# A change to a kernel

A Trainium2 kernel in raw Bass. Each change is traced through the code before it is run; then its result is given, and at the end why.

## The inputs

From the reference program:

~~~python
D_MODEL = 1024
BATCH = 1
SEQ = 256
DEPTH = 2
CHUNK = 64
N_MIXERS = 2
GLA_HEADS = 4
GLA_DK = D_MODEL // 2
GLA_DV = D_MODEL
GLA_DK_HEAD = GLA_DK // GLA_HEADS
GLA_DV_HEAD = GLA_DV // GLA_HEADS
GLA_GATE_RANK = 16
GLA_GATE_TAU = 16.0
GLA_IN_WIDTH = 2 * GLA_DK + 2 * GLA_DV + GLA_GATE_RANK
ATT_HEADS = 16
ATT_HEAD_DIM = D_MODEL // ATT_HEADS
LEFT_CHUNKS = 8
BAND = (LEFT_CHUNKS + 1) * CHUNK
MAX_REL = 128
N_REL = 2 * MAX_REL + 1
D_FF = 4 * D_MODEL
DEEPNORM_ALPHA = (2.0 * DEPTH) ** 0.25
DEEPNORM_BETA = (8.0 * DEPTH) ** -0.25
LN_EPS = 1e-5
RMS_EPS = 1e-6
NEG_INF = -1e30
N_GLA_LAYERS = (DEPTH + 1) // 2
N_ATT_LAYERS = DEPTH // 2
DEPTH_2 = 1
POOL_WIDTH = D_MODEL // 2
POOL_GROUPS = 4
POOL_GROUP_DIM = POOL_WIDTH // POOL_GROUPS
POOL_WINDOWS = (2, 4, 8, 16)
N_HEADS = 8
HEAD_DIM = 64
ATTN_WIDTH = N_HEADS * HEAD_DIM
ROT_DIM = HEAD_DIM // 4
ROPE_THETA = 500000.0
IDX_HEADS = 8
IDX_DIM = 64
TOPK_MAX = 256
Q_BLOCK = 128
N_BRANCH = 2
D_FF_2 = 2816
def setup_inputs(seed=0):
    out = dict(first_inputs(seed))
    for name, value in second_inputs(seed + 1).items():
        if name != "x":
            out[name + "_2"] = value
    return out
def setup_inputs(seed=0):
    import zlib
    import numpy as np
    out = dict(_drawn_inputs(seed))
    spreads = {}
    factors = {'gla_b_gk': 4.377,
     'gla_g_norm': 6.865,
     'att_b_in': 4.776,
     'att_rel_bias': 4.151,
     'conv_b_2': 4.264}
    for name, (base, spread) in spreads.items():
        noise = np.random.default_rng([zlib.crc32(name.encode()), seed]).standard_normal(out[name].shape)
        drawn = base * np.exp(spread * noise) if base else spread * noise
        out[name] = __import__('jax').numpy.asarray(drawn.astype(out[name].dtype))
    for name, factor in factors.items():
        out[name] = (out[name] * factor).astype(out[name].dtype)
    return out
~~~

## The kernel

This version passes the check below. Parts that the changes do not touch are left out, as marked.

~~~python
from contextlib import ExitStack
import numpy as np
import concourse.bass as bass
from concourse import mybir
F32 = mybir.dt.float32
F32R = mybir.dt.float32r
I32 = mybir.dt.int32
ACT = mybir.ActivationFunctionType
ALU = mybir.AluOpType
AX = mybir.AxisListType
P = 128
D = 1024
KT = D // P
S = 256
# ... lines 15 to 25 left out
TAKEN = -3e38
POOL_WINDOWS = (2, 4, 8, 16)
ATT2_H = 8
IDX_H = 8
# ... lines 30 to 33 left out
FT2 = D_FF2 // P
CW = 2048
N_RAW, N_SPLIT, N_ADA_RING = 3, 3, 4
ADA_COLS = 6 * D
# ... lines 38 to 43 stand in the diff
def chunk_sizes():
    full, out = CW, []
    out += [KT * P] + [full] * 16
    out += [full] * (2 * (D_FF // 256))
# ... lines 48 to 64 left out
W = {name: i for i, name in enumerate(USES)}
# ... lines 66 to 68 left out
VEC_PARTS = [("c", KT), ("b_ada", DEPTH * 48), ("ln_g", 4 * KT), ("ln_b", 4 * KT), ("b_gk", 4),
             ("g_norm", 8), ("att_b", 24), ("pool_scale", 4), ("norm_mix", 8), ("norm_ffn", 8),
             ("conv_b", 2 * FT2), ("conv_w", 3 * 2 * FT2), ("norm_final", 8)]
VEC = {}
_at = 0
for _name, _n in VEC_PARTS:
    VEC[_name] = _at
# ... lines 76 to 82 stand in the diff
        self.sem, self.n = sem, 0
    def of(self, ins):
        ins.then_inc(self.sem, 1)
        self.n += 1
        return self.n
def build(nc, weights, ada, vecs, x_in, x_rows, ln_rows, final_row, w_gk2, rel_bias, pool_w, rope, pool_count, out):
    with ExitStack() as ctx:
        def sb(name, shape, dt=F32):
            return ctx.enter_context(nc.sbuf_tensor(name, shape, dt))
        def sem(name):
            return ctx.enter_context(nc.semaphore(name))
# ... lines 94 to 104 left out
        ada_raw = [sb(f"ada_raw{i}", [P, CW]) for i in range(N_ADA_RING)]
        c_row = sb("c_row", [P, D])
# ... lines 107 to 111 left out
        act_hi = sb("act_hi", [P, KT, S], F32R)
        act_lo = sb("act_lo", [P, KT, S], F32R)
        vec = sb("vec", [P, N_VEC])
        mods.append(sb("mods1", [P, 48]))
        norm_scale = sb("norm_scale", [P, 2, KT])
# ... lines 117 to 145 left out
        ps = ctx.enter_context(nc.psum_tensor("ps", [P, 8, 512], F32))
        work = [ps[:, b, :] for b in range(2)]
        y_acc = ps[:, 2:6, :].rearrange("p a (b n) -> p (a b) n", b=2)
        def v_of(name, n=0):
            return vec[:, VEC[name] + n:VEC[name] + n + 1]
        def mod(layer, which, n=None):
            if n is None:
                return mods[layer][:, which * KT:(which + 1) * KT]
            return mods[layer][:, which * KT + n:which * KT + n + 1]
        def bank(w):
            return work[w % 2]
# ... lines 157 to 160 left out
        def turned_tile(at, t, k):
            if at in BY_HALF:
                return ps[:, TURN_BANKS[at][2 * t + k // 4], k % 4 * P:(k % 4 + 1) * P]
            return ps[:, TURN_BANKS[at][k // 2], k % 2 * S + t * P:k % 2 * S + (t + 1) * P]
        def turned_pair(at, k):
            return ps[:, TURN_BANKS[at][k // 2], k % 2 * S:(k % 2 + 1) * S]
# ... lines 167 to 267 left out
        MLPS = ((D_FF // 256, 2, J_MLP0, "up0_", 0), (D_FF // 256, 2, J_MLP1, "up1_", 16), (FT2, 1, J_CONV, "cv", 32))
        def up_chunk(m, i):
            n = MLPS[m][0]
            return MLPS[m][2] + (2 * n - 4 if i == n - 1 else max(2 * i - 1, 0))
        def up_use(m, i):
            return W[f"{MLPS[m][3]}{i}"]
# ... lines 274 to 277 left out
        u_summed, u_mods, q1_in, mods_in = (sem(n) for n in ("u_summed", "u_mods", "q1_in", "mods_in"))
# ... lines 279 to 287 left out
        lo_full = [sem(f"lo_full{i}") for i in range(N_SPLIT)]
        chunk_done = sem("chunk_done")
        bank_free = [sem(f"bank_free{i}") for i in range(2)]
        ada_used, gates_in, gates_out = sem("ada_used"), sem("gates_in"), sem("gates_out")
        consts_in, gla_consts_in, zeros_in = sem("consts_in"), sem("gla_consts_in"), sem("zeros_in")
        act_step, dve_step, pool_step = sem("act_step"), sem("dve_step"), sem("pool_step")
        scale_in, hi_in, cast_in, lo_in, x_in_place = (sem(n) for n in ("scale_in", "hi_in", "cast_in", "lo_in", "x_in_place"))
        c_exp, c_done, c_summed, c_row_in, y_bank, normed, act_normed, shift_in, x_turned, v_done, ss_in, var_in, row_pow, full_in = (
# ... lines 296 to 327 left out
        ROOT_AT, SHIFT_AT = (0, 2, 4, 6, 10, 12), (0, 2, 4)
        def y_ready(at, t, n):
            if t == n == 1:
                return chunk_done, TAILS[at][1] + 1
# ... lines 332 to 337 stand in the diff
            return act_normed, 3 * at + (3 if t else n + 1)
        def sync_program(e):
            e.dma_start(vec[:, :], vecs).then_inc(vec_in, 16)
            e.dma_start(dev[:, :, :], x_in).then_inc(x_arrived, 16)
            e.dma_start(g_w2[:, :], w_gk2).then_inc(w2_in, 16)
# ... lines 343 to 349 stand in the diff
                    e.wait_ge(lo_full[j % N_SPLIT], (j - N_RAW) // N_SPLIT + 1)
                e.dma_start(weight_raw[j % N_RAW][:, 0:size], weights[j, :, 0:size]).then_inc(raw_full[j % N_RAW], 16)
                if j == J_GLA + 5:
# ... lines 353 to 358 left out
        def tensor_program(e):
            def mm(o, a, b, start=False):
                return e.matmul(o, a, b, start=start, stop=False, skip_group_check=True)
# ... lines 362 to 364 left out
                def at(n, k):
                    c = slice(n * P, (n + 1) * P)
                    start = fresh and k == 0 and outs[n][1] not in [b for _, b in outs[:n]]
                    if token_major:
                        a, al, b, bl = m_hi[:, k, c], m_lo[:, k, c], wh[:, k, :], wl[:, k, :]
                        return outs[n][0], (a, b), (al, b), (a, bl), start
                    a, al, b, bl = wh[:, k, c], wl[:, k, c], m_hi[:, k, :], m_lo[:, k, :]
                    return outs[n][0], (a, b), (a, bl), (al, b), start
                return at
            def chunk(j, outs, m_hi, m_lo, nk=KT, wide=256, ready=None):
                at = products(j, outs, m_hi, m_lo, nk, wide, True, False)
                e.wait_ge(hi_full[j % N_SPLIT], j // N_SPLIT + 1)
                for n in range(len(outs)):
                    for k in range(nk):
                        o, one, two, _, start = at(n, k)
                        if ready and n == 0:
                            e.wait_ge(*ready(k))
                        mm(o, *one, start=start)
                        mm(o, *two)
                e.wait_ge(lo_full[j % N_SPLIT], j // N_SPLIT + 1)
                for n in range(len(outs)):
                    for k in range(nk):
# ... lines 387 to 406 stand in the diff
                ts, c = slice(t * P, (t + 1) * P), slice(n * HALF, (n + 1) * HALF)
                for k in range(nk):
                    b = w[:, k, c]
                    if lo and j in MOVED and k == nk - 1 and n == 1:
                        b = weight_lo[j % N_SPLIT][:, nk * D - HALF + ASIDE:nk * D + ASIDE]
                    last = mm(y_of(at, t, n), m_hi[:, k0 + k, ts], b, start=fresh and not lo and k == 0)
                    if not lo:
                        mm(y_of(at, t, n), m_lo[:, k0 + k, ts], w[:, k, c])
                return last
            def row_half(j, at, t, m_hi, m_lo, k0, nk, fresh):
                e.wait_ge(hi_full[j % N_SPLIT], j // N_SPLIT + 1)
                for n in range(2):
                    rows_of(j, at, t, n, m_hi, m_lo, k0, nk, fresh, False)
                e.wait_ge(lo_full[j % N_SPLIT], j // N_SPLIT + 1)
# ... lines 421 to 480 left out
            def v_half(j, t, w, ready=None, turn_at=None):
                ts = slice(t * P, (t + 1) * P)
                e.wait_ge(*emptied(w))
                for c in range(2):
# ... lines 485 to 487 left out
                    e.wait_ge(hi_full[(j + c) % N_SPLIT], (j + c) // N_SPLIT + 1)
                    for k in range(4):
                        if ready:
                            e.wait_ge(*ready(4 * c + k))
                        mm(bank(w), act_hi[:, 4 * c + k, ts], wh[:, k, :], start=(c == k == 0))
                        mm(bank(w), act_lo[:, 4 * c + k, ts], wh[:, k, :])
                    e.wait_ge(lo_full[(j + c) % N_SPLIT], (j + c) // N_SPLIT + 1)
                    for k in range(4):
                        last = mm(bank(w), act_hi[:, 4 * c + k, ts], wl[:, k, :])
                    if t:
                        last.then_inc(chunk_done, 1)
                if t == 0:
                    last.then_inc(v_done, 1)
            def keep_busy(use, n):
                e.wait_ge(*emptied(W[use]))
                for _ in range(n):
                    e.matmul(bank(W[use])[:, 0:P], ones_sq[:, :], ident[:, :], start=True, stop=True, skip_group_check=True)
            def mixer_values(j):
# ... lines 506 to 517 stand in the diff
                    for k in range(4):
                        last = mm(bank(W[f"mv{t}"]), act_hi[:, 4 * c + k, ts], ws[c][1][:, k, :])
                    return last
                e.wait_ge(*emptied(W["mv0"]))
# ... lines 522 to 533 stand in the diff
                return [(bank(w)[:, i * S:(i + 1) * S], w % 2) for i in range(n)]
            def y_tiles(first, n):
                return [(y_acc[:, first + i, :], 2 + (first + i) // 2) for i in range(n)]
            def project(j, w):
                e.wait_ge(*emptied(w))
                chunk(j, work_tiles(w), act_hi, act_lo)
            def first_mods(f):
                slot = f % N_ADA_RING
                raw = ada_raw[slot][:, 0:D].rearrange("p (k n) -> p k n", k=KT)
                e.wait_ge(ada_full[slot], 16 * (f // N_ADA_RING + 1))
                if f >= 2:
                    e.wait_ge(u_mods, f - 1)
                for k in range(KT):
                    last = mm(ps[:, 6 + f % 2, 0:P], raw[:, k, :], c_act[:, k:k + 1].broadcast_to([P, P]), start=(k == 0))
                last.then_inc(u_summed, 1)
            def first_chunk(j, outs, wide, tiles):
# ... lines 550 to 552 left out
                for k in tiles:
                    e.wait_ge(lo_in, LO_U + k + 1)
                    for n in range(len(outs)):
                        o, one, two, three, start = at(n, k)
# ... lines 557 to 566 left out
            for _ in range(U_BUSY):
                e.matmul(ps[:, 5, 0:P], ones_sq[:, :], ident[:, :], start=True, stop=True, skip_group_check=True)
            first = ((0, work_tiles(W["gk"], 1), P), (1, work_tiles(W["q0"]), 256),
                     (2, [(q1_ps[:, n, :], 4) for n in range(2)], 256))
            for f in range(4):
                first_mods(f)
            first_mods(4)
            first_chunk(*first[0], range(3))
# ... lines 575 to 584 stand in the diff
            for c in first:
                first_chunk(*c, (6, 7)).then_inc(chunk_done, 1)
            e.wait_ge(*evacuated(W["gk"]))
            e.wait_ge(w2_in, 16)
# ... lines 589 to 680 left out
            out0_half(0, 1).then_inc(chunk_done, 1)
# ... lines 682 to 685 left out
            out0_half(1, 1).then_inc(chunk_done, 1)
            gla_turn(3)
            tail(0, [((lo_in, LO_GLA + 2 * h + 2), gla_hi, gla_lo, 2 * h) for h in (2, 3)], 2)
            e.wait_ge(lo_in, LO_GLA + KT)
            turn(0, 0)
            keep_busy("up0_0", 10)
            turn(0, 1)
            keep_busy("up0_0", 5)
            def up_down(m, at):
                n_blocks, tiles, _, _, h0 = MLPS[m]
                def down(i):
# ... lines 697 to 703 stand in the diff
                    project(up_chunk(m, i), up_use(m, i))
                project(up_chunk(m, n_blocks - 1), up_use(m, n_blocks - 1))
                down(n_blocks - 3)
                if m == 2:
                    last_tail([((hid_lo_in, h0 + i + 1), hid_hi[m][i % 2], hid_lo[m][i % 2])
                               for i in (n_blocks - 2, n_blocks - 1)])
                else:
                    tail(at + 1, [((hid_lo_in, h0 + i + 1), hid_hi[m][i % 2], hid_lo[m][i % 2], 0)
                                  for i in (n_blocks - 2, n_blocks - 1)], tiles)
# ... lines 713 to 901 left out
            for h in range(2):
# ... lines 903 to 906 left out
                chunk(J_MERGE + 2 * h, y_tiles(0, 4), m_mix_hi, m_mix_lo, nk=4, wide=512,
                      ready=(lambda k: (mix_lo_in, k + 1)) if h == 0 else None)
# ... lines 909 to 912 left out
                chunk(J_MERGE + 2 * h + 1, y_tiles(4, 4), m_o_hi, m_o_lo, nk=4, wide=512,
                      ready=(lambda k: (att_out, k + 1)) if h == 0 else None)
# ... lines 915 to 925 left out
        def scalar_program(e):
            own = Steps(act_step)
            def split_hi(j):
                r, h, size = j % N_RAW, j % N_SPLIT, SIZES[j]
                e.wait_ge(raw_full[r], 16 * (j // N_RAW + 1))
                if j >= N_SPLIT:
                    e.wait_ge(chunk_done, j - N_SPLIT + 1)
                e.activation(weight_hi[h][:, 0:size], weight_raw[r][:, 0:size], ACT.Copy).then_inc(hi_full[h], 1)
            def evacuate(j, w, dst, src, scale=1.0):
                e.wait_ge(chunk_done, j + 1)
                e.activation(dst, src, ACT.Copy, scale=scale).then_inc(bank_free[w % 2], 1)
            def modulation(at, k):
                if at < 3:
                    return norm_scale[:, 0, k:k + 1], norm_scale[:, 1, k:k + 1], ACT.Identity
                return v_of("norm_mix" if at == 3 else "norm_ffn", k), 0.0, ACT.Copy
            def input_hi(at):
                for k in range(KT):
                    if k % 4 == 0:
                        e.wait_ge(x_turned, 4 * at + 3 + k // 4)
                    scale, bias, func = modulation(at, k)
                    if k % 4 < 2:
                        e.activation(act_hi[:, k, :], turned_pair(at, k), func, bias=bias, scale=scale).then_inc(hi_in, 1)
                        e.activation(square[:, k, :], turned_pair(at, k), func, bias=bias, scale=scale).then_inc(hi_in, 1)
# ... lines 949 to 954 stand in the diff
                for k in range(4):
                    src = turned_tile(at, t, k)
                    scale, bias, func = modulation(at, k)
                    e.activation(act_hi[:, k, ts], src, func, bias=bias, scale=scale).then_inc(hi_in, 1)
                    if t:
                        e.wait_ge(lo_in, LO_AT[at] + k + 1)
                    e.activation(full[:, k, :], src, func, bias=bias, scale=scale).then_inc(hi_in, 1)
                for k in range(4, KT):
                    e.wait_ge(full_in, FULL_AT[at] + 4 * t + k - 3)
                    e.activation(act_hi[:, k, ts], full[:, k, :], ACT.Copy).then_inc(hi_in, 1)
            def norm_rows(at, t, n):
                z = dev_rows[:, t, n * HALF:(n + 1) * HALF]
                e.wait_ge(shift_in, SHIFT_AT[at] + t + 1)
                e.activation(z, z, ACT.Identity, bias=row_root[:, t, 2:3],
                             scale=row_root[:, t, 1:2]).then_inc(act_normed, 1)
# ... lines 970 to 978 left out
            for k in range(KT):
                scale, bias = norm_scale[:, 0, k:k + 1], mod(0, 0, k)
# ... lines 981 to 1120 left out
            def att_exp1(h):
                for a, cols in ((0, slice(0, P)), (1, slice(P, 3 * P))):
                    x = 2 * h + a
                    e.wait_ge(s_max, x + 1)
                    e.activation(at_s[h % 2][:, cols], at_s[h % 2][:, cols], ACT.Exp, bias=at_stat[:, 0, x:x + 1],
                                 accum_out=at_stat[:, 1, x:x + 1]).then_inc(s_exp, 1)
            def att_exp(n, h, s, st):
                e.wait_ge(s_max, 2 * n + 1)
                e.activation(s[h % 2][:, 0:P], s[h % 2][:, 0:P], ACT.Exp, bias=st[h % 2][:, 0:1],
                             accum_out=st[h % 2][:, 2:3]).then_inc(s_exp, 1)
                e.wait_ge(s_max, 2 * n + 2)
                e.activation(s[h % 2][:, P:3 * P], s[h % 2][:, P:3 * P], ACT.Exp, bias=st[h % 2][:, 1:2],
                             accum_out=st[h % 2][:, 3:4]).then_inc(s_exp, 1)
# ... lines 1134 to 1139 left out
            def att_out_hi(n):
                e.wait_ge(o_turned, n + 1)
                e.activation(at_hi[:, n, :], ps[:, 6 + n % 2, S:2 * S], ACT.Identity,
                             bias=v_of("att_b", 16 + n)).then_inc(cast_in, 1)
# ... lines 1144 to 1171 left out
            input_hi(2)
            mlp(1)
            def row_squares(at, t, n):
                e.wait_ge(x_added, 4 * (at - 3) + 2 * t + n + 1)
                e.activation(junk[:, 2 * t + n, :], res[:, t, n * HALF:(n + 1) * HALF], ACT.Square,
                             scale=D ** -0.5, accum_out=square_sum[:, t, n:n + 1]).then_inc(ss_in, 1)
            split_hi(HELD[3])
            for n in range(2):
# ... lines 1180 to 1190 stand in the diff
            split_hi(J_MIX + 4)
            e.wait_ge(chunk_done, J_MIX + 3)
            e.activation(m_ik[:, :], bank(W["idx"])[:, 0:S], ACT.Copy).then_inc(ik_in, 1)
            e.activation(m_iw_rows[0:IDX_H, :], bank(W["idx"])[0:IDX_H, S:2 * S], ACT.Copy,
                         scale=IDX_H ** -0.5).then_inc(bank_free[W["idx"] % 2], 1)
# ... lines 1196 to 1203 left out
            def index_relu(h):
# ... lines 1205 to 1207 left out
                e.activation(relu_tmp[h % 2], ps[:, 2 + h % 4, 0:3 * P], ACT.Relu, scale=HD ** -0.5).then_inc(idx_relu, 1)
# ... lines 1209 to 1224 left out
            for h in range(ATT2_H):
# ... lines 1226 to 1229 left out
                if h in (4, 5):
                    e.wait_ge(pool_mm, h - 3)
                    e.wait_ge(roped, 21)
                    for g in (2 * (h - 4), 2 * (h - 4) + 1):
                        e.activation(m_mix_hi[:, g, :], bank(W[f"pool{h - 4}"])[:, g % 2 * S:(g % 2 + 1) * S], ACT.Copy,
                                     scale=v_of("pool_scale", g)).then_inc(mix_hi_in, 1)
# ... lines 1236 to 1246 left out
            for h in range(2):
                split_hi(J_MERGE + 2 * h + 2)
                split_hi(J_MERGE + 2 * h + 3)
                for i in range(2):
                    c = slice(4 * h + 2 * i, 4 * h + 2 * i + 2)
                    e.wait_ge(merge_sum, 2 * h + i + 1)
                    e.wait_ge(chunk_done, J_MERGE)
                    e.activation(act_hi[:, c, :], dev[:, c, :], ACT.Copy).then_inc(merge_cast, 1)
            for i in range(3):
                split_hi(J_OUT2 + 2 + i)
            for n in range(2):
                row_squares(4, 0, n)
            row_squares(4, 1, 0)
            for n in range(2):
# ... lines 1261 to 1267 stand in the diff
                e.wait_ge(chunk_done, up_chunk(2, i) + 1)
                if i >= 2:
                    e.wait_ge(hid_lo_in, 32 + i - 1)
                for x in range(2):
                    col = FT2 * x + i
                    e.activation(cv[p][:, x, :], halves(w)[:, x, :], ACT.Identity, bias=v_of("conv_b", col),
                                 scale=v_of("conv_w", 2 * 2 * FT2 + col)).then_inc(conv_in, 1)
                if mid is not None:
# ... lines 1276 to 1279 left out
                if i >= 2:
                    e.wait_ge(chunk_done, down_chunk(2, i - 2) + 1)
# ... lines 1282 to 1298 left out
        def vector_program(e):
            own = Steps(dve_step)
            def split_lo(j, part=0, parts=1):
# ... lines 1302 to 1310 left out
                ins = e.tensor_tensor(weight_lo[h][:, a + at:b + at], weight_raw[r][:, c], weight_hi[h][:, c].bitcast(F32),
# ... lines 1312 to 1315 left out
            def ada_chunk():
                n = ada_at[0]
                ada_at[0] += 1
                (layer, which), q, slot = MODS[(n - KT) // 4], (n - KT) % 4, n % N_ADA_RING
                e.wait_ge(ada_full[slot], 16 * (n // N_ADA_RING + 1))
                e.wait_ge(c_row_in, 1)
                for x in range(2):
                    raw, col = ada_raw[slot][:, x * D:(x + 1) * D], KT * which + 2 * q + x
                    ins = e.scalar_tensor_tensor(out=raw, in0=raw, scalar=1.0, in1=c_row[:, :], op0=ALU.mult, op1=ALU.mult,
                                                 accum_out=mods[layer][:, col:col + 1])
                ins.then_inc(ada_used, 1)
            def add_bias(layer, which, kinds=1):
                w, b = kinds * KT, VEC["b_ada"] + 48 * layer + KT * which
                m = mods[layer][:, KT * which:KT * which + w]
                e.wait_ge(ada_used, mods_end(layer, which + kinds - 1))
                e.tensor_tensor(m, m, vec[:, b:b + w], ALU.add).then_inc(mods_in, 1)
            def gate_columns(at):
# ... lines 1333 to 1335 left out
                e.wait_ge(ada_used, mods_end(layer, which))
                e.scalar_tensor_tensor(out=m, in0=m, scalar=1.0, in1=vec[:, b:b + KT], op0=ALU.add,
                                       op1=ALU.add).then_inc(gates_in, 1)
            def first_input():
# ... lines 1340 to 1355 stand in the diff
                                    ALU.subtract).then_inc(lo_in, 1)
                e.wait_ge(c_row_in, 1)
                for f in range(KT):
                    feature_sums(f)
                    if f:
                        residue(f - 1)
                    mods_of_tile(f)
                    if f in (2, 4, 6):
# ... lines 1364 to 1374 stand in the diff
                        e.wait_ge(hi_in, HI_AT[at] + k // 4 * 6 + 2 * (k % 4) + 2)
                    else:
                        e.wait_ge(hi_in, HI_AT[at] + k // 4 * 6 + k % 4 + 3)
                        e.wait_ge(full_in, FULL_AT[at] + k // 4 * 2 + k % 4 - 1)
                    e.tensor_tensor(act_lo[:, k, :], square[:, k, :], act_hi[:, k, :].bitcast(F32),
                                    ALU.subtract).then_inc(lo_in, 1)
                if at < 3:
                    e.wait_ge(scale_in, at + 1)
                for a in (0, 4):
                    if a and between:
                        between()
                    e.wait_ge(x_turned, 4 * at + 3 + a // 4)
                    for k in (a + 2, a + 3):
                        full_value(at, k, square[:, k, :], turned_pair(at, k))
                    for k in range(a, a + 4):
                        residue(k)
            def input_lo_half(at, t, between=None):
                ts = slice(t * P, (t + 1) * P)
                if t == 0 and at < 3:
                    e.wait_ge(scale_in, at + 1)
                def residue(k):
                    e.wait_ge(hi_in, HI_AT[at] + 12 * t + (2 * k + 2 if k < 4 else k + 5))
                    if k >= 4:
                        e.wait_ge(full_in, FULL_AT[at] + 4 * t + k - 3)
                    e.tensor_tensor(act_lo[:, k, ts], full[:, k, :], act_hi[:, k, ts].bitcast(F32),
                                    ALU.subtract).then_inc(lo_in, 1)
                for k in range(4):
                    residue(k)
                    if k == 0:
                        e.wait_ge(x_turned, 4 * at + 2 * t + 2)
                    if t:
                        e.wait_ge(hi_in, HI_AT[at] + k + 9)
                        e.wait_ge(lo_in, LO_AT[at] + k + 5)
                    full_value(at, k + 4, full[:, k + 4, :], turned_tile(at, t, k + 4))
                if between:
                    between()
                for k in range(4, KT):
                    residue(k)
# ... lines 1413 to 1422 left out
            def ln_part(at, t, n, between=None):
# ... lines 1424 to 1427 left out
                ins = e.tensor_tensor(z, y_of(at, t, n), gate_row(at)[:, n * HALF:(n + 1) * HALF], ALU.mult)
# ... lines 1429 to 1473 left out
            def residual(idx):
# ... lines 1475 to 1479 left out
                for t in range(ST):
                    e.wait_ge(dve_step, i[t])
                    e.scalar_tensor_tensor(out=res[:, t, :], in0=row_b[:, :], scalar=ALPHA, in1=res[:, t, :], op0=ALU.mult,
                                           op1=ALU.add).then_inc(x_in_place, 1)
            def square_root(at, t):
                e.wait_ge(ss_in, 4 * (at - 3) + 2 * t + 2)
                e.tensor_scalar(row_root[:, t, 2:3], square_sum[:, t, 0:1], square_sum[:, t, 1:2], RMS_EPS, ALU.add,
                                ALU.add).then_inc(var_in, 1)
# ... lines 1488 to 1491 left out
            def add_part(at, t, n):
                c = slice(n * HALF, (n + 1) * HALF)
                e.wait_ge(*y_ready(at, t, n))
                e.tensor_tensor(res[:, t, c], y_of(at, t, n), res[:, t, c], ALU.add).then_inc(x_added, 1)
            e.wait_ge(c_exp, 1)
            n = own.of(e.tensor_scalar(c_act[:, :], c_act[:, :], 1.0, None, ALU.add))
            e.wait_ge(dve_step, n)
            n = own.of(e.reciprocal(c_act[:, :], c_act[:, :]))
            e.wait_ge(dve_step, n)
# ... lines 1501 to 1513 stand in the diff
            n = own.of(e.scalar_tensor_tensor(out=g_en[:, :], in0=g_la[:, :], scalar=0.0, in1=g_e[:, :], op0=ALU.min,
                                              op1=ALU.subtract))
            e.wait_ge(dve_step, n)
            e.wait_ge(gla_consts_in, 10)
            e.tensor_tensor_scan(out=g_la[:, :], data0=g_scan, data1=g_en[:, :], initial=0.0, op0=ALU.mult,
                                 op1=ALU.add).then_inc(cum_in, 1)
            cum4 = g_la[:, :].rearrange("p (c t) -> p c t", t=CHUNK)
            e.wait_ge(cum_in, 1)
            e.tensor_tensor(g_qn[:, :, :].rearrange("p h (c t) -> p (h c) t", t=CHUNK),
                            cum4[:, :, CHUNK - 1:CHUNK].broadcast_to([P, GLA_H * NCH, CHUNK]), cum4,
                            ALU.subtract).then_inc(end_in, 1)
# ... lines 1525 to 1762 left out
            input_lo(2)
            split_lo(HELD[2])
            mlp(1)
            ln_variance(0, [ln_part(3, 0, n) for n in range(2)])
# ... lines 1767 to 1777 stand in the diff
                a, b = rope_tmp[0][:, 0:m, :], rope_tmp[1][:, 0:m, :]
                cb, sb_ = (v.unsqueeze(1).broadcast_to([P, m, S]) for v in (cos_t, sin_t))
                e.wait_ge(*at)
                e.wait_ge(tables_in[0], 16)
# ... lines 1782 to 1785 left out
                e.tensor_tensor(b, ps[:, 7, 0:m * S].rearrange("p (a t) -> p a t", a=m), sb_, ALU.mult).then_inc(roped, 1)
                e.wait_ge(roped, 3 * n + 2)
                e.tensor_tensor(x, a, b, ALU.add).then_inc(roped, 1)
            def index_sum(h):
                e.wait_ge(idx_relu, h + 1)
                e.wait_ge(iw_in, 1)
                for a, cols in ((0, slice(0, P)), (1, slice(P, 3 * P))):
                    rel, w = relu_tmp[h % 2][:, cols], m_iw[:, a, h:h + 1]
                    if h == 0:
                        ins = e.tensor_scalar(m_score[:, cols], rel, w, None, ALU.mult)
                    else:
                        e.wait_ge(idx_sum, 2 * (h - 1) + a + 1)
                        ins = e.scalar_tensor_tensor(out=m_score[:, cols], in0=rel, scalar=w, in1=m_score[:, cols],
# ... lines 1799 to 1801 left out
            def top(n):
                for i in range(top_at[0], top_at[0] + n):
# ... lines 1804 to 1808 left out
                    if i // 2 % 2 == 0:
                        ins = e.max(m_top[:, a, :], m_score[:, cols])
                    else:
                        ins = e.match_replace(m_score[:, cols], m_top[:, a, :], m_score[:, cols], TAKEN)
# ... lines 1813 to 1858 left out
            def pool_residue(half):
                for i in range(2):
# ... lines 1861 to 1865 left out
                    ins = e.tensor_scalar(pool_scaled, bank(W[f"pool{half}"])[:, i * S:(i + 1) * S], v_of("pool_scale", g), None,
# ... lines 1867 to 1894 left out
            for h in range(2):
# ... lines 1896 to 1906 left out
                for i, c in enumerate(cs):
                    e.wait_ge(att_gated, 2 * h + i + 1)
                    e.tensor_tensor(dev[:, c, :], dev[:, c, :], square[:, c, :], ALU.add).then_inc(merge_sum, 1)
                for i, c in enumerate(cs):
                    e.wait_ge(merge_cast, 2 * h + i + 1)
                    e.wait_ge(merge_sum, 2 * h + i + 1)
                    e.tensor_tensor(act_lo[:, c, :], dev[:, c, :], act_hi[:, c, :].bitcast(F32),
                                    ALU.subtract).then_inc(merged, 1)
# ... lines 1915 to 1918 left out
                add_part(4, 0, n)
            add_part(4, 1, 0)
            square_root(4, 0)
# ... lines 1922 to 1928 stand in the diff
                b = halves(w)
                def tap(n, x):
                    return v_of("conv_w", 2 * FT2 * n + FT2 * x + i)
                if half_lo is not None:
                    split_lo(half_lo, 0, 2)
                e.wait_ge(conv_in, 2 * i + 2)
                steps = [own.of(e.scalar_tensor_tensor(
                    out=cv[p][:, x, 1:S], in0=b[:, x, 0:S - 1], scalar=tap(1, x), in1=cv[p][:, x, 1:S], op0=ALU.mult,
                    op1=ALU.add)) for x in range(2)]
                e.wait_ge(dve_step, steps[0])
                e.scalar_tensor_tensor(out=cv[p][:, 0, 2:S], in0=b[:, 0, 0:S - 2], scalar=tap(0, 0),
                                       in1=cv[p][:, 0, 2:S], op0=ALU.mult, op1=ALU.add).then_inc(conv_tap, 1)
                e.wait_ge(dve_step, steps[1])
                e.scalar_tensor_tensor(out=cv[p][:, 1, 2:S], in0=b[:, 1, 0:S - 2], scalar=tap(0, 1),
                                       in1=cv[p][:, 1, 2:S], op0=ALU.mult, op1=ALU.add).then_inc(bank_free[w % 2], 1)
# ... lines 1944 to 1986 left out
        def gpsimd_program(e):
            own = Steps(pool_step)
            loaded = [0]
            def load_ada(n=1):
# ... lines 1991 to 1997 stand in the diff
                    e.dma_start(ada_raw[i % N_ADA_RING][:, :], ada[i]).then_inc(ada_full[i % N_ADA_RING], 16)
                    loaded[0] = i + 1
            def head_power(h):
                e.wait_ge(o_squared, 2 * h + 2)
                n = own.of(e.tensor_tensor(head_sum[:, h, :], head_sum[:, h, :], rms_eps[:, :], ALU.add))
# ... lines 2003 to 2145 left out
        def _(e):
# ... lines 2147 to 2149 left out
def _weights(a):
# ... lines 2151 to 2193 left out
    out = np.zeros((len(parts), P, CW), np.float32)
    for j, x in enumerate(parts):
        assert x.shape[1] == SIZES[j], (j, x.shape, SIZES[j])
        out[j, :, :x.shape[1]] = x
    return out
# ... lines 2199 to 2205 stand in the diff
        if (layer, which) in GATE_MODS:
            x = x.reshape(D, P, KT).transpose(2, 1, 0)
        else:
            x = x.reshape(D, KT, P).transpose(1, 2, 0)
        out.append(x.reshape(4, 2, P, D).transpose(0, 2, 1, 3).reshape(4, P, CW))
    return np.ascontiguousarray(np.concatenate(out))
def _cols(v):
    return np.ascontiguousarray(v).reshape(-1, P).T
# ... lines 2214 to 2230 left out
def kernel(**inputs):
# ... lines 2232 to 2235 left out
    vec = np.concatenate([
# ... lines 2237 to 2266 left out
~~~

## The check

Each version is built for the chip and then run in the instruction-level simulator with its race detector on. The run must end, and the outputs must be finite and agree with the reference within bounds. A version can fail by a data race, a semaphore race, a deadlock, NaN or inf, wrong values, a read of memory that it has not written, or a refusal by the build. The simulator fills memory that was never written with NaN and refuses most reads of bytes that still belong to an earlier tile. The race detector takes semaphore waits and drains, with what follows from them, as order. Queue order serves between TensorE's matmuls and transposes, except in the row-tile case below; on another engine it does not order a compute instruction's write after an earlier compute instruction's read, whatever the distance. It also counts as data races, when nothing orders them, two engines on one PSUM bank and 32-partition quadrant, reads included; two matmuls from different row tiles of one tiling mode into one bank and quadrant; and two Pool instructions in which different Q7 cores both read or both write the same 16 partitions, the cores being counted from each operand's start partition. A wait on an engine's compute instruction covers its earlier compute instructions. Most reads of SBUF or PSUM bytes last written under another tensor's name are refused, padding included.

## Change 1, to the kernel above

~~~diff
--- before.py
+++ after.py
@@ -38,6 +38,7 @@
 ADA_CHUNKS = KT * ADA_COLS // CW
 HALF = 512
 U_BUSY = 4
+U_TILES = 6
 LINE, STAYING, MOVING = 256, 128, 64
 ASIDE = 40
 INDEX_W = 2 * HD + IDX_H
@@ -76,7 +77,8 @@
     _at += _n
 N_VEC = _at
 LO_U, LO_GLA, LO_LN0, LO_LN1, LO_ATT, LO_LN2, LO_MIX, LO_FFN = 0, 8, 16, 24, 40, 48, 56, 72
-LO_AT, HI_AT, FULL_AT = (LO_LN0, LO_LN1, LO_LN2, LO_MIX, LO_FFN), (16, 28, 52, 64, 88), (0, 4, 12, 16, 24)
+LO_AT, HI_AT, FULL_AT = (LO_LN0, LO_LN1, LO_LN2, LO_MIX, LO_FFN), (16, 28, 52, 64, 80), (0, 4, 12)
+MIX_FIRST = 6
 HELD = (J_MLP0 + 1, J_ATT + 1, J_MLP1 + 1, J_MIX + 1, J_CONV + 1)
 class Steps:
     def __init__(self, sem):
@@ -332,6 +334,10 @@
             return y_bank, 3 * at + 2 * t + n + 1
         def x_ready(at, t=0):
             return lambda k: (lo_in, LO_AT[at] + KT * t + k + 1)
+        def hi_ready(at, t=0):
+            if at >= 3:
+                return lambda k: (hi_in, HI_AT[at] + KT * t + k + 1)
+            return lambda k: (hi_in, HI_AT[at] + k // 4 * 6 + (2 * (k % 4) + 1 if k % 4 < 2 else k % 4 + 3))
         def rows_normed(at, t, n):
             if t == 1 and n == 0:
                 return normed, at + 1
@@ -343,7 +349,7 @@
             for j, size in enumerate(SIZES):
                 if j < N_RAW:
                     if j:
-                        e.wait_ge(ada_used, 1 + j)
+                        e.wait_ge(ada_used, 2 * j)
                 else:
                     if j == N_RAW:
                         e.wait_ge(ada_used, KT - 1)
@@ -387,20 +393,22 @@
                         o, _, _, three, _ = at(n, k)
                         last = mm(o, *three)
                 last.then_inc(chunk_done, 1)
-            def chunk_by_k(j, w, ready):
+            def chunk_by_k(j, w, hi, lo):
                 e.wait_ge(*emptied(w))
                 at = products(j, work_tiles(w), act_hi, act_lo, KT, 256, True, False)
                 e.wait_ge(hi_full[j % N_SPLIT], j // N_SPLIT + 1)
+                e.wait_ge(lo_full[j % N_SPLIT], j // N_SPLIT + 1)
                 for k in range(KT):
-                    e.wait_ge(*ready(k))
+                    e.wait_ge(*hi(k))
                     for n in range(2):
-                        o, one, two, _, start = at(n, k)
+                        o, one, _, three, start = at(n, k)
                         mm(o, *one, start=start)
-                        mm(o, *two)
-                e.wait_ge(lo_full[j % N_SPLIT], j // N_SPLIT + 1)
-                for n in range(2):
-                    for k in range(KT):
-                        last = mm(at(n, k)[0], *at(n, k)[3])
+                        mm(o, *three)
+                for k in range(KT):
+                    e.wait_ge(*lo(k))
+                    for n in range(2):
+                        o, _, two, _, _ = at(n, k)
+                        last = mm(o, *two)
                 last.then_inc(chunk_done, 1)
             def rows_of(j, at, t, n, m_hi, m_lo, k0, nk, fresh, lo):
                 w = (weight_lo if lo else weight_hi)[j % N_SPLIT][:, 0:nk * D].rearrange("p (k n) -> p k n", k=nk)
@@ -506,12 +514,17 @@
                 ws = [[x[(j + c) % N_SPLIT][:, 0:CW].rearrange("p (k n) -> p k n", k=4) for x in (weight_hi, weight_lo)]
                       for c in range(2)]
                 def high(t, c):
-                    ts, ready = slice(t * P, (t + 1) * P), x_ready(3, t)
+                    ts = slice(t * P, (t + 1) * P)
                     e.wait_ge(hi_full[(j + c) % N_SPLIT], (j + c) // N_SPLIT + 1)
                     for k in range(4):
-                        e.wait_ge(*ready(4 * c + k))
+                        e.wait_ge(*hi_ready(3, t)(4 * c + k))
                         mm(bank(W[f"mv{t}"]), act_hi[:, 4 * c + k, ts], ws[c][0][:, k, :], start=(c == k == 0))
-                        mm(bank(W[f"mv{t}"]), act_lo[:, 4 * c + k, ts], ws[c][0][:, k, :])
+                def residues(t, tiles):
+                    ts = slice(t * P, (t + 1) * P)
+                    for k in tiles:
+                        e.wait_ge(*x_ready(3, t)(k))
+                        last = mm(bank(W[f"mv{t}"]), act_lo[:, k, ts], ws[k // 4][0][:, k % 4, :])
+                    return last
                 def low(t, c):
                     ts = slice(t * P, (t + 1) * P)
                     e.wait_ge(lo_full[(j + c) % N_SPLIT], (j + c) // N_SPLIT + 1)
@@ -522,12 +535,15 @@
                 high(0, 0)
                 low(0, 0)
                 high(0, 1)
-                keep_busy("mv1", 6)
+                residues(0, range(MIX_FIRST))
                 turn(3, 1)
-                keep_busy("mv1", 3)
+                residues(0, range(MIX_FIRST, KT))
+                keep_busy("mv1", 2)
                 high(1, 0)
-                low(1, 0).then_inc(chunk_done, 1)
+                low(1, 0)
                 high(1, 1)
+                residues(1, range(4)).then_inc(chunk_done, 1)
+                residues(1, range(4, KT))
                 low(0, 1).then_inc(v_done, 1)
                 low(1, 1).then_inc(chunk_done, 1)
             def work_tiles(w, n=2):
@@ -575,10 +591,8 @@
             first_mods(5)
             first_chunk(*first[0], (3,))
             first_chunk(*first[1], range(2))
-            first_mods(6)
             first_chunk(*first[0], (4,))
             first_chunk(*first[1], range(2, 5))
-            first_mods(7)
             first_chunk(*first[0], (5,))
             first_chunk(*first[1], (5,))
             first_chunk(*first[2], range(6))
@@ -697,7 +711,7 @@
                     p = i % 2
                     e.wait_ge(hid_lo_in, h0 + i + 1)
                     row_chunk(down_chunk(m, i), at + 1, hid_hi[m][p], hid_lo[m][p], 0, tiles, i == 0)
-                chunk_by_k(up_chunk(m, 0), up_use(m, 0), x_ready(at))
+                chunk_by_k(up_chunk(m, 0), up_use(m, 0), hi_ready(at), x_ready(at))
                 project(up_chunk(m, 1), up_use(m, 1))
                 for i in range(2, n_blocks - 1):
                     down(i - 2)
@@ -949,6 +963,16 @@
                     else:
                         e.wait_ge(full_in, FULL_AT[at] + k // 4 * 2 + k % 4 - 1)
                         e.activation(act_hi[:, k, :], square[:, k, :], ACT.Copy).then_inc(hi_in, 1)
+            def root_mean_hi(at, t=None):
+                for k in range(KT):
+                    if t is None and k % 4 == 0:
+                        e.wait_ge(x_turned, 4 * at + 3 + k // 4)
+                    elif t is not None and k % 4 == 0:
+                        e.wait_ge(x_turned, 4 * at + 2 * t + 1 + k // 4)
+                    scale, bias, func = modulation(at, k)
+                    src = turned_pair(at, k) if t is None else turned_tile(at, t, k)
+                    dst = act_hi[:, k, :] if t is None else act_hi[:, k, t * P:(t + 1) * P]
+                    e.activation(dst, src, func, bias=bias, scale=scale).then_inc(hi_in, 1)
             def input_hi_half(at, t):
                 ts = slice(t * P, (t + 1) * P)
                 e.wait_ge(x_turned, 4 * at + 2 * t + 1)
@@ -1180,11 +1204,11 @@
                 row_squares(3, 0, n)
             for n in range(2):
                 scale_rows(3, 0, n)
-            input_hi_half(3, 0)
+            root_mean_hi(3, 0)
             for n in range(2):
                 row_squares(3, 1, n)
             scale_rows(3, 1, 1)
-            input_hi_half(3, 1)
+            root_mean_hi(3, 1)
             for t in range(ST):
                 split_hi(J_MIX + 2 + t)
                 v_out(J_MIX, W[f"mv{t}"], m_v[:, t, :], t)
@@ -1261,7 +1285,7 @@
                 scale_rows(4, 0, n)
             row_squares(4, 1, 1)
             scale_rows(4, 1, 1)
-            input_hi(4)
+            root_mean_hi(4)
             split_hi(HELD[4])
             def conv(i, mid=None):
                 w, p = W[f"cv{i}"], i % 2
@@ -1340,16 +1364,20 @@
                 def feature_sums(f):
                     slot = f % N_ADA_RING
                     e.wait_ge(ada_full[slot], 16 * (f // N_ADA_RING + 1))
-                    raw = ada_raw[slot][:, D:2 * D]
-                    e.scalar_tensor_tensor(out=raw, in0=raw, scalar=1.0, in1=c_row[:, :], op0=ALU.mult, op1=ALU.mult,
-                                           accum_out=mod(0, 1, f)).then_inc(ada_used, 1)
+                    for x in range(0 if f >= U_TILES else 1, 2):
+                        raw = ada_raw[slot][:, x * D:(x + 1) * D]
+                        ins = e.scalar_tensor_tensor(out=raw, in0=raw, scalar=1.0, in1=c_row[:, :], op0=ALU.mult,
+                                                     op1=ALU.mult, accum_out=mod(0, x, f))
+                    ins.then_inc(ada_used, 1)
                 def mods_of_tile(f):
                     b = VEC["b_ada"] + f
                     e.wait_ge(ada_used, f + 1)
                     e.scalar_tensor_tensor(out=norm_scale[:, 0, f:f + 1], in0=mod(0, 1, f), scalar=1.0,
                                            in1=vec[:, b + KT:b + KT + 1], op0=ALU.add, op1=ALU.add).then_inc(u_scale, 1)
-                    e.wait_ge(u_summed, f + 1)
-                    e.tensor_tensor(mod(0, 0, f), ps[:, 6 + f % 2, 0:1], vec[:, b:b + 1], ALU.add).then_inc(u_mods, 1)
+                    if f < U_TILES:
+                        e.wait_ge(u_summed, f + 1)
+                    shift = ps[:, 6 + f % 2, 0:1] if f < U_TILES else mod(0, 0, f)
+                    e.tensor_tensor(mod(0, 0, f), shift, vec[:, b:b + 1], ALU.add).then_inc(u_mods, 1)
                 def residue(f):
                     e.wait_ge(hi_in, 2 * f + 2)
                     e.tensor_tensor(act_lo[:, f, :], square[:, f, :], act_hi[:, f, :].bitcast(F32),
@@ -1364,11 +1392,15 @@
                         split_lo(f // 2 - 1)
                 residue(KT - 1)
             def full_value(at, k, dst, src):
-                if at < 3:
-                    ins = e.tensor_scalar(dst, src, norm_scale[:, 0, k:k + 1], norm_scale[:, 1, k:k + 1], ALU.mult, ALU.add)
-                else:
-                    ins = e.tensor_scalar(dst, src, v_of("norm_mix" if at == 3 else "norm_ffn", k), None, ALU.mult)
-                ins.then_inc(full_in, 1)
+                e.tensor_scalar(dst, src, norm_scale[:, 0, k:k + 1], norm_scale[:, 1, k:k + 1], ALU.mult,
+                                ALU.add).then_inc(full_in, 1)
+            def root_mean_lo(at, tiles, t=None):
+                for k in tiles:
+                    e.wait_ge(*hi_ready(at, t or 0)(k // 2 * 2 + 1 if t is None else k // 4 * 4 + 3))
+                    c = slice(0, S) if t is None else slice(t * P, (t + 1) * P)
+                    src = turned_pair(at, k) if t is None else turned_tile(at, t, k)
+                    e.scalar_tensor_tensor(out=act_lo[:, k, c], in0=src, scalar=v_of("norm_mix" if at == 3 else "norm_ffn", k),
+                                           in1=act_hi[:, k, c].bitcast(F32), op0=ALU.mult, op1=ALU.subtract).then_inc(lo_in, 1)
             def input_lo(at, between=None):
                 def residue(k):
                     if k % 4 < 2:
@@ -1501,13 +1533,13 @@
             e.tensor_tensor(c_act[:, :], c_act[:, :], vec[:, VEC["c"]:VEC["c"] + KT], ALU.mult).then_inc(c_done, 1)
             ada_at[0] = KT
             first_input()
+            ada_chunk()
+            ada_chunk()
             split_lo(3)
-            ada_chunk()
             e.wait_ge(gate_done, 1)
             for h in range(GLA_H):
                 e.tensor_scalar(g_la[:, h * S:(h + 1) * S], gate_ps[:, h, :], v_of("b_gk", h), None,
                                 ALU.add).then_inc(gate_read, 1)
-            ada_chunk()
             split_lo(4)
             e.wait_ge(gate_read, GLA_H)
             e.wait_ge(log_gate, 1)
@@ -1767,11 +1799,13 @@
             last_rows(0, last_scaled(0))
             step = ln_part(3, 1, 0, lambda: square_root(3, 0))
             ln_variance(1, [step, ln_part(3, 1, 1)])
-            input_lo_half(3, 0)
             last_rows(1, last_scaled(1))
+            root_mean_lo(3, range(3), 0)
             square_root(3, 1)
+            root_mean_lo(3, range(3, MIX_FIRST), 0)
             rms_second(3)
-            input_lo_half(3, 1)
+            root_mean_lo(3, range(MIX_FIRST, KT), 0)
+            root_mean_lo(3, range(KT), 1)
             split_lo(HELD[3])
             def rope(n, x, at):
                 m = x.shape[1]
@@ -1922,7 +1956,7 @@
             add_part(4, 1, 1)
             square_root(4, 1)
             rms_second(4)
-            input_lo(4)
+            root_mean_lo(4, range(KT))
             split_lo(HELD[4])
             def conv(i, half_lo=None, whole_lo=None, wait_lo=None):
                 w, p = W[f"cv{i}"], i % 2
@@ -1991,7 +2025,7 @@
                 for i in range(loaded[0], min(loaded[0] + n, DEPTH * ADA_CHUNKS)):
                     if i >= N_ADA_RING:
                         e.wait_ge(ada_used, i - N_ADA_RING + 1)
-                        if i < KT + N_ADA_RING:
+                        if i < U_TILES + N_ADA_RING:
                             e.wait_ge(u_summed, i - N_ADA_RING + 1)
                     if i == KT:
                         e.wait_ge(ada_full[(KT - 1) % N_ADA_RING], 16 * ((KT - 1) // N_ADA_RING + 1))
@@ -2199,7 +2233,8 @@
 def _ada(w):
     t = w.reshape(DEPTH, KT, P, 6, D)
     shift, scale = t[0, :, :, 0].reshape(KT, P, KT, P), t[0, :, :, 1].reshape(D, KT, P)
-    shift = shift.transpose(2, 1, 0, 3).reshape(KT, P, D)
+    late = t[0, :, :, 0].reshape(D, KT, P).transpose(1, 2, 0)
+    shift = np.concatenate([shift.transpose(2, 1, 0, 3).reshape(KT, P, D)[:U_TILES], late[U_TILES:]])
     out = [np.concatenate([shift, scale.transpose(1, 2, 0)], 2)]
     for layer, which in MODS:
         x = t[layer, :, :, which]
~~~

### Trace

1. The hunks in order.
 - `U_TILES = 6` is new. `HI_AT[4]` goes from 88 to 80, `FULL_AT` loses two entries, and `MIX_FIRST = 6` and `hi_ready` are new.
 - Sync: raw chunks 1 and 2 wait for `ada_used` 2 and 4 instead of 2 and 3.
 - `chunk_by_k`: hi products come first and act_lo products last, with `lo_full` awaited early.
 - `mixer_values`: act_lo products move to `residues`, some `keep_busy` calls go, and one `chunk_done` moves.
 - `first_mods(6)` and `(7)` are removed.
 - ACT: `root_mean_hi` replaces the input functions at 3 and 4.
 - DVE: shift sums for f = 6, 7, then `root_mean_lo` and reordered calls.
 - Pool: the `u_summed` bound becomes i < 10.
 - Host: `_ada` gets another shift layout for tiles 6 and 7.

2. Counts of `hi_in`. The first input gives 16. At 0 gives 12 (28), at 1 gives 24 (52), at 2 gives 12 (64). At 3 now gives 2 × 8 = 16, which is 80, and that equals `HI_AT[4]`. `full_in` gets 4, 8 and 4, so the starts 0, 4, 12 hold and no later printed increment follows. `lo_in` at 3 still gets 3+3+2+8 = 16, from 56 to 72. At 4 it gets 8.

3. `hi_ready` for at < 3. `input_hi` increments act_hi 0 as 1, square 0 as 2, act_hi 1 as 3, square 1 as 4, then act_hi 2 as 5 and act_hi 3 as 6. The formula gives 1, 3, 5, 6, and 7 for k=4. Every value covers the act_hi write. For at 3, t=1, k=7 the value is 64+8+8 = 80, the last increment.

4. `chunk_by_k`. Could the early `lo_full` wait close a cycle? The chunk is `up_chunk(m, 0)`, which is J with no offset; the HELD one is J+1. Its `split_lo` needs raw, hi and an older `chunk_done`. Neither `input_lo` nor `root_mean_lo` waits for this PE chunk, so DVE reaches the split either way. Products: (hi,hi) with start at k=0, (act hi, weight lo), then (weight hi, act lo) make all three, and `last` is the final matmul. `start` is false for n=1 since both outputs share one bank. The wait on all eight `lo_in` values still precedes any later PE write into the turned banks.

5. `chunk_by_k` now writes its work bank after hi tile 0 only. Could that bank be one still being read as a turned bank? The passing code wrote it after `lo_in` of tile 0 while tiles 1 to 7 were still unread, tile 1 lying in tile 0's bank, so the work bank had to be outside those banks already. Closed.

6. `root_mean_lo`, at 4. Tile k waits for hi of `k // 2 * 2 + 1`: tiles 0 and 1 wait for 82, tiles 6 and 7 for 88. A pair shares one bank, so ACT has left that bank before DVE reads it. At 3, t=0, tile 0 waits for 68 and tile 4 for 72; four tiles share a bank in the half layout, so ACT has left it too. In a pair layout the same waits cover both banks.

7. Operands of the new `scalar_tensor_tensor`: one PSUM tensor, one SBUF tensor bitcast to F32, a [P,1] scalar and an F32R output in SBUF. The Trainium skill's PSUM page permits one PSUM tensor input for VectorE. The arithmetic is norm·x − hi, the same residue. act_lo is written after `hi_in`, ACT waited for `x_turned`, and the turn follows the older act_lo reads on PE, so the write after read is ordered.

8. `mixer_values`. In order: high(0,0), low(0,0), high(0,1), residues of tiles 0-5, turn(3,1), residues 6-7, two busy matmuls in mv1, high(1,0) with a fresh start, low(1,0), high(1,1), residues(1,0..3) with `chunk_done`. That increment follows every use of slot J's hi and lo: hi for t=0 tiles 0-3, hi for t=1 and both lows. The final one follows residues 4-7 and both low(·,1). `v_done` sits on low(0,1), after all t=0 products. Increments on `chunk_done` stay at two.

9. Does turn(3,1) meet a DVE reader? Before, PE had awaited all eight t=0 residues by then. Now DVE may still read tiles 6 and 7 from `TURN_BANKS[3][1]`. The turn writes entries [2] and [3] if 3 is in `BY_HALF`. Both tables are left out. The half functions read four tiles per `x_turned` count, at `4*at + 2*t + 1`, which fits four separate entries, and nothing printed makes entries coincide. The place stays a risk that the printed lines do not turn into a fault.

10. Cycle at the mix? DVE: last_rows(1), lo 0-2, `square_root(3,1)` waiting for ss_in 4, lo 3-5, `rms_second`, lo 6-7. ACT: root_mean_hi(3,0), then squares of t=1, which need `x_added` 3 and 4. `last_rows(1)` supplies those before any root_mean_lo, provided its hidden waits do not rest on later ACT work. ACT never waits for lo now. PE reaches turn(3,1) after lo 5, which does not need it. No cycle.

11. First input. For f < 6, x runs over 1 only; for f=6 and 7 over 0 and 1. x=0 accumulates into `mod(0,0,f)`, and the increment is on x=1. `mods_of_tile` waits for `ada_used` f+1, whose instruction is the later one, so both sums are covered. `u_mods` still reaches 8. Host: `late[f][p, d]` is W[d, f·128+p], multiplied by `c_row[d]`, the layout that scale uses. Chunks 0-5 keep the matmul layout.

12. Pool ring. i=9 waits for `u_summed` 6, the final value. i=10 and 11 overwrite chunks 6 and 7, which only DVE reads, closed by `ada_used` 7 and 8. `first_mods(5)` waits for `u_mods` 4. Later PE use of banks 6 and 7 comes after `lo_in` 8, which follows DVE's PSUM reads on that engine.

13. Raw chunk 2 now needs `ada_used` 4, from feature_sums(3), which follows residue(1) and `split_lo(0)`. Does something before it need chunk 2? `split_lo(2)` stands at f=6 and `split_lo(1)` at f=4. ACT's `split_hi(2)` sits in left-out lines; a place before tile 1's activations would hang. PE needs chunk 2 after first[1] tile 5. Chunk 1 keeps its value 2.

14. Two `ada_chunk` calls in front of the gate wait need loads 8 and 9, whose printed waits are `ada_used` 5 and 6 and `u_summed` 5 and 6, all met. Where Pool calls `load_ada` is left out. The order of ada chunks is unchanged, so `mods_end` counts hold.

15. Forecast. Counts, layouts and bank handovers agree in the printed lines. The riskiest new access is DVE's read of turned tiles 6 and 7 beside turn(3,1); `TURN_BANKS[at][2 * t + k // 4]` closes it by giving the halves separate entries, subject to the hidden table. Hidden placements of `split_hi(2)` and `load_ada` leave a smaller hang risk. A pass is expected.

Verdict before the run: it passes the check (chance of passing: 77 in 100).

### Result

The version passed the check.

## Why change 1 passed

A near version failed with a data race:

~~~text
PsumBankConflict: PSUM bank conflict (core 0): DVE READ(ps) and the earlier Activation READ(ps) both use PSUM bank 6, partitions 0-31, and nothing orders them: the earlier instruction is Activation instruction #336 and engine DVE is only synchronized with Activation instructions through #333.
Prior Instruction I-8640 : ACT Activation out=[dt.float32r@act_hi_set+768:[[2048, 128], [1, 128]]] in=[dt.float32@ps_set+3456:[[4096, 128], [1, 128]], 0, dt.float32@vec_set+211:[[408, 128], [1, 1]], 0] func=ActivationFunctionType.Copy  update:S[hi_in]++1
[cut]
~~~

From that version to this one (the hunks that bear on the fault; 8 others are left out):

~~~diff
--- before.py
+++ after.py
@@ -1394,5 +1397,5 @@
             def root_mean_lo(at, tiles, t=None):
                 for k in tiles:
-                    e.wait_ge(*hi_ready(at, t or 0)(k))
+                    e.wait_ge(*hi_ready(at, t or 0)(k // 2 * 2 + 1 if t is None else k // 4 * 4 + 3))
                     c = slice(0, S) if t is None else slice(t * P, (t + 1) * P)
                     src = turned_pair(at, k) if t is None else turned_tile(at, t, k)
~~~

The easiest place to break is `root_mean_lo`, because DVE now reads the turned PSUM tiles itself while ACT reads them in `root_mean_hi`. The near version waited for `hi_ready(at, t or 0)(k)`, so tile 0 of half 0 needed only `hi_in` 65.

The message names an ACT read at `ps_set+3456`, which is bank 6 plus 3 × 128, into `act_hi_set+768`: tile 3, half 0. DVE was synchronized through Activation #333. Tile 3 is #336, so #333 is likely tile 0. `turned_tile` puts four tiles in one bank, so DVE could read tile 0 while ACT read tile 3.

This version waits for `k // 4 * 4 + 3` with halves: `hi_in` 68 for tiles 0-3 and 72 for 4-7. With pairs, `k // 2 * 2 + 1` gives 82 for tiles 0 and 1 and 88 for the last two. ACT has thus left a bank before DVE enters it.

The message states the checker's rule, reads included. The Trainium skill's PSUM page gives the same rule for the chip: two engines, one bank and quadrant. The older at-3 path was guarded by `x_turned` at `4 * at + 2 * t + 2` before DVE's PSUM reads of tiles 4-7, while ACT read tiles 0-3 from another bank.

The trace in hindsight. The forecast was right. Step 6 decided it, with the right rule and values.

Step 5 is false in "tiles 1 to 7 were still unread". In `input_lo`, `full_value` for tiles 2 and 3 precedes `residue(0)`, so those PSUM tiles had been read by the first residue. The argument did not exclude their bank.

Step 14 is incomplete in "whose printed waits are": load 8 also waits for `ada_full[3]` at 32.

Step 15 ranks `turn(3, 1)` as the riskiest access, while the near failure lay at the wait of step 6.

The offset 3456 confirms the half layout at 3. The pass settles, for the simulator, the open doubts of steps 9, 10, 13 and 14, which rested on left-out lines: turned banks, `last_rows`, `split_hi(2)` and the `load_ada` calls.

To carry over. When a change makes a second engine read PSUM tiles directly, make its wait cover the other engine's last access to the whole bank, worked out for each tile layout, and not just the access to the same tile.
